# A change to a kernel

A Trainium2 kernel in raw Bass. Each change is traced through the code before it is run; then its result is given, and at the end why.

## The inputs

From the reference program:

~~~python
D_MODEL = 1024
BATCH = 1
SEQ = 512
DEPTH = 2
GRID_W = 64
CTX_LEN = 256
N_MIXERS = 2
N_ATT = (DEPTH + 1) // 2
N_RWKV = DEPTH // 2
HEAD_DIM = 64
ATT_Q_HEADS = D_MODEL // HEAD_DIM
ATT_KV_HEADS = ATT_Q_HEADS // 4
ATT_GROUP = ATT_Q_HEADS // ATT_KV_HEADS
WINDOW = 128
BLOCK = 128
ROPE_BASE = 10000.0
RWKV_HEADS = D_MODEL // HEAD_DIM
DECAY_LORA = 64
ICLR_LORA = 64
GATE_LORA = 128
D_FF = 4 * D_MODEL
NORM_EPS = 1e-6
GN_EPS = 64e-5
NEG_INF = -1e30
F32 = jnp.float32
PLE_DIM = 256
N_EVEN = (DEPTH + 1) // 2
N_ODD = DEPTH // 2
DA_HEADS = 4
DA_HEAD_DIM = 64
DA_V_DIM = 2 * DA_HEAD_DIM
DA_QK_WIDTH = DA_HEADS * 2 * DA_HEAD_DIM
DA_WIDTH = DA_HEADS * DA_V_DIM
HG_HEADS = 4
HG_KDIM = 128
HG_VDIM = 128
HG_KWIDTH = HG_HEADS * HG_KDIM
HG_WIDTH = HG_HEADS * HG_VDIM
HG_CHUNK = 64
DL_HEADS = 16
DL_HEAD_DIM = D_MODEL // DL_HEADS
DL_PAIRS = ((128, 1), (512, 4), (2048, 16))
FFN_DIM = 4 * D_MODEL
ROPE_THETA = 500000.0
ROT_DIM = 64 // 4
ALPHA = (2 * DEPTH) ** 0.25
def setup_inputs(seed=0):
    out = dict(first_inputs(seed))
    for name, value in second_inputs(seed + 1).items():
        if name != "x":
            out[name + "_2"] = value
    return out
def setup_inputs(seed=0):
    import zlib
    import numpy as np
    out = dict(_drawn_inputs(seed))
    spreads = {}
    factors = {'ada_b': 2.792,
     'att_q_gain': 8.0,
     'att_k_gain': 8.0,
     'att_sink': 8.0,
     'rwkv_w1': 5.484,
     'rwkv_w2': 5.829,
     'rwkv_gn_g': 3.213,
     'rwkv_gn_b': 46.947,
     'da_lambda_2': 5.601,
     'da_subln_g_2': 64.0,
     'hg_lb_logits_2': 26.859,
     'hg_norm_g_2': 64.0,
     'ple_norm_g_2': 4.297,
     'ln1_g_2': 4.101,
     'ln1_b_2': 4.279,
     'ln2_g_2': 4.182,
     'ln2_b_2': 4.528}
    for name, (base, spread) in spreads.items():
        noise = np.random.default_rng([zlib.crc32(name.encode()), seed]).standard_normal(out[name].shape)
        drawn = base * np.exp(spread * noise) if base else spread * noise
        out[name] = jnp.asarray(drawn.astype(out[name].dtype))
    for name, factor in factors.items():
        out[name] = (out[name] * factor).astype(out[name].dtype)
    return out
~~~

## The kernel

This version passes the check below. Parts that the changes do not touch are left out, as marked.

~~~python
from contextlib import ExitStack
import math
import numpy as np
import concourse.bass as bass
from concourse import mybir
P = 128
F32 = mybir.dt.float32
F32R = mybir.dt.float32r
ALU = mybir.AluOpType
ACT = mybir.ActivationFunctionType
AX = mybir.AxisListType
MUL, ADD, SUB, MAX, MIN = ALU.mult, ALU.add, ALU.subtract, ALU.max, ALU.min
T = 512
TC = 256
TT = T + TC
CH = 64
# ... lines 17 to 24 left out
    at = 0
# ... lines 26 to 36 left out
class Sig:
# ... lines 38 to 40 left out
    def up(self, *key, by=1):
        self.n += by
        assert not self.final or self.value[key] == self.n, (self.name, key)
        self.value[key] = self.n
        return self.sem, by
    def at(self, *key):
        assert not self.final or key in self.value, (self.name, key)
        return self.sem, self.value.get(key, 1)
    def all(self):
        return self.sem, max(self.value.values(), default=1)
    def now(self):
# ... lines 52 to 69 left out
        for kind, q in MLP_STEPS:
# ... lines 71 to 96 left out
def _units():
    out, of_panel, held = [], {}, {}
    started = {}
    for p, (_, stage, kc) in enumerate(PANELS):
# ... lines 101 to 103 left out
        nb = 2 if stage in ("feat", "odd") else 3
# ... lines 105 to 112 left out
def program(nc, ins, out_d, scratch):
    ctx = ExitStack()
    uid = [0]
    def alloc(stack, shape, dt=F32, name="t"):
        uid[0] += 1
        return stack.enter_context(nc.sbuf_tensor(f"{name}{uid[0]}", shape, dt))
    sigs = []
    def sig(name):
        sigs.append(Sig(ctx, nc, name))
        return sigs[-1]
    def after(e, *done):
        for s in done:
            e.wait_ge(*s.all())
    B = [ctx.enter_context(nc.psum_tensor(f"ps{i}", [P, 512], F32)) for i in range(8)]
    CST = alloc(ctx, [P, 5, P], name="cst")
# ... lines 128 to 137 left out
    ID, ONES, BONES = CST[:, 0, :], CST[:, 1, :], CST[:, 2, :]
# ... lines 139 to 147 left out
    BOTH = [MAIN, CTX]
# ... lines 149 to 170 left out
        p, kc, m, _, held, _ = UNITS[u]
# ... lines 172 to 178 left out
        p, kc, m, _, _, _ = UNITS[u]
# ... lines 180 to 282 left out
        def __init__(self, name, st, src, hi, lo, segs, layer, which, banks, order, room=None):
# ... lines 284 to 373 left out
    AUNITS = []
# ... lines 375 to 387 left out
        o, n, _ = BOTH[s]
# ... lines 389 to 584 left out
    NSM = alloc(st2, [P, 3, 4, 8], name="nsm")
# ... lines 586 to 595 left out
    def att_pe(e):
# ... lines 597 to 610 left out
        def out(n):
# ... lines 612 to 614 left out
            nb = len(blocks)
# ... lines 616 to 644 left out
    def att_act(e):
# ... lines 646 to 655 left out
        def soft(n):
            nb, s, sm = len(AUNITS[n][2]), S4[n % 3], NSM[:, n % 3, :, :]
# ... lines 658 to 703 left out
    def att_dve(e):
# ... lines 705 to 717 left out
        def maxima(n):
            g, q0, blocks, nw, mask = AUNITS[n]
            nb, s, sm = len(blocks), S4[n % 3], NSM[:, n % 3, :, :]
# ... lines 721 to 729 left out
        def soft(n):
            g, nb, s, sm = AUNITS[n][0], len(AUNITS[n][2]), S4[n % 3], NSM[:, n % 3, :, :]
# ... lines 732 to 768 left out
        def __init__(self, u0, mm, ac, dv, src, segs, add, tail, then, ready=None):
# ... lines 770 to 829 left out
    class Mlp:
        def __init__(self, stage, src, segs, st, HH, HL, gate, alpha, tick, norm, tail=None, then=(), bank_read=None):
# ... lines 832 to 855 left out
        def key(self, t):
            kind, q, m, s, u, f = self.tiles[t]
            return ("unit", u) if s == len(self.segs) - 1 else ("tile", t)
        def free(self, e, t):
            if t >= 0:
                kind, f = self.tiles[t][0], self.tiles[t][5]
# ... lines 862 to 978 left out
    def mlp0_dve(e):
        for i in range(18):
            n1.dve_step(e, i)
            if i == 1:
                dve_lo(e, mlp0.u0 + 1)
# ... lines 984 to 990 stand in the diff
    XX = alloc(stF, [P, 8, TT], name="xx")
    XMH, XML = alloc(stF, [P, 8, TT], F32R, "xmh"), alloc(stF, [P, 8, TT], F32R, "xml")
    BS = alloc(stF, [P, 8, T], name="bs")
    st3 = ExitStack()
    RS = alloc(st3, [P, TT], name="rs")
    st3.close()
    SCN = alloc(stF, [P, T], name="scn")
    MX = [alloc(stF, [P, TT], name="mx") for _ in range(2)]
    LR = [alloc(stF, [P, TT], name="lr"), alloc(stF, [64, TT], name="lr")]
# ... lines 1000 to 1005 stand in the diff
    XSAVE, ATS = scratch["xs"], scratch["at"]
    fn_ac, fn_dv = sig("fnorm_act"), sig("fnorm_dve")
    ft_mm, ft_ac, ft_dv = sig("feat_mm"), sig("feat_act"), sig("feat_dve")
    scn_in, x_out = sig("scn_in"), sig("x_saved")
    tm_out = [sig(f"tile{i}_stored") for i in range(12)]
    ft_po = sig("feat_pool")
# ... lines 1012 to 1017 stand in the diff
    MIXES = [(1, BOTH, 1, 0), (4, BOTH, 1, 1), (5, [MAIN], 2, 2), (0, [MAIN], 8, 4), (2, BOTH, 8, 12), (3, BOTH, 8, 20)]
    DECAYS = [(d, m, sg) for m in range(8) for sg in BOTH for d in range(2)]
    KV = [(m, s) for m in range(8) for s in range(2)]
    def fe_dst(idx, m, sg):
        o, n, _ = sg
        return FE[o // CH:(o + n) // CH, :, idx, m, :].rearrange("c p t -> p c t")
# ... lines 1024 to 1031 left out
    def alone(e, s):
        if s.n:
            e.wait_ge(*s.now())
    def feat_pe(e):
# ... lines 1036 to 1038 left out
        def tile(g, i, s):
            t = FT_ORDER.index((g, i, s))
            mu, segs, nu, u0 = MIXES[g]
            sg = segs[s]
            if t > 3:
                e.wait_ge(*ft_ac.at("evac", *FT_ORDER[t - 4]))
            u = FU + u0 + i
            hi, lo = unit(u)
            out = B[t % 4][:, 0:sg[1]]
            e.wait_ge(*w_lo.at(u))
            for k in range(8):
                xh, xl = XMH[:, k, sg[0]:sg[0] + sg[1]], XML[:, k, sg[0]:sg[0] + sg[1]]
                if i == 0 and s == 0:
                    e.wait_ge(*ft_dv.at("mix", g, k))
                e.matmul(out, hi[:, k, :], xh, start=k == 0, stop=False)
                e.matmul(out, lo[:, k, :], xh, start=False, stop=False)
                x = e.matmul(out, hi[:, k, :], xl, start=False, stop=k == 7)
                if i == nu - 1 and s == len(segs) - 1 and k < 7:
                    x.then_inc(*ft_mm.up("mixed", g, k))
            x.then_inc(*ft_mm.up(*ft_key(g, i, s)))
            if i == nu - 1 and s == len(segs) - 1:
                ft_mm.also("mixed", g, 7)
        def together(g):
            mu, segs, nu, u0 = MIXES[g]
            todo = [(i, s) for i in range(nu) for s in range(len(segs))]
            for i, s in todo:
                t = FT_ORDER.index((g, i, s))
                if t > 3:
                    e.wait_ge(*ft_ac.at("evac", *FT_ORDER[t - 4]))
            for k in range(8):
                e.wait_ge(*ft_dv.at("mix", g, k))
                for i, s in todo:
# ... lines 1071 to 1079 left out
                    if k == 7:
                        x.then_inc(*ft_mm.up(*ft_key(g, i, s)))
                if k < 7:
                    x.then_inc(*ft_mm.up("mixed", g, k))
            ft_mm.also("mixed", g, 7)
        def decay(q):
            d, m, (o, n, c) = DECAYS[q]
            rows = slice(64 * d, 64 * d + 64)
            if q == 0:
                e.wait_ge(*ft_ac.at("w2", 1))
            if q > 1:
                e.wait_ge(*ft_ac.at("dec", q - 2))
            e.matmul(B[4 + q % 2][:, 0:n], TM[10 + m // 4][rows, m % 4 * P:m % 4 * P + P], LR[0][rows, o:o + n],
                     start=True, stop=True).then_inc(*ft_mm.up("dec", q))
        def knorm(t):
            m, s = KV[t]
            o, n, _ = BOTH[s]
            e.wait_ge(*ft_po.at("ksq", t))
            if t > 0:
                e.wait_ge(*ft_dv.at("floor", t - 1))
            else:
                e.wait_ge(*ft_ac.at("dec", 31))
            e.matmul(B[4][:, 0:n], BONES, TM[4 * (t % 3) + 3][:, 0:n], start=True, stop=True).then_inc(*ft_mm.up("ksum", t))
        def rates(m):
            for s, (o, n, _) in enumerate(BOTH):
                if m > 0:
                    e.wait_ge(*ft_ac.at("at", m - 1, s))
                else:
                    e.wait_ge(*ft_ac.at("a2"))
                e.matmul(B[6 + s][:, 0:n], A2[:, m * P:m * P + P], LR[1][:, o:o + n], start=True,
                         stop=True).then_inc(*ft_mm.up("at", m, s))
        def bonus(m):
            e.wait_ge(*ft_dv.at("rk", m))
            if m > 0:
                e.wait_ge(*ft_ac.at("bonus", m - 1))
            else:
                e.wait_ge(*ft_ac.at("at", 7, 0))
            e.matmul(B[6][:, :], BONES, BS[:, m, :], start=True, stop=True).then_inc(*ft_mm.up("bonus", m))
# ... lines 1118 to 1123 left out
            rates(i)
        for t in range(18):
            if t < 16:
                tile(4, *KV[t])
            if 0 < t < 17:
# ... lines 1129 to 1136 stand in the diff
        for s, (o, n, c) in enumerate(BOTH):
            e.wait_ge(*n3.mm.at(s))
            e.activation(RS[:, o:o + n], B[6 + s][:, 0:n], ACT.Ln, scale=1.0 / 1024, bias=vec("e6")).then_inc(*fn_ac.up("ln", s))
            e.wait_ge(*fn_ac.at("ln", s))
            e.activation(RS[:, o:o + n], RS[:, o:o + n], ACT.Exp, scale=-0.5).then_inc(*fn_ac.up("r", s))
        for s, sg in enumerate(BOTH):
# ... lines 1143 to 1150 left out
        def mix(g, before=lambda k: None):
            mu, segs, nu, u0 = MIXES[g]
            a, z = segs[0][0], segs[-1][0] + segs[-1][1]
            for k in range(8):
                e.wait_ge(*ft_dv.at("mx", g, k))
                if g:
                    e.wait_ge(*ft_mm.at("mixed", g - 1, k))
                e.activation(XMH[:, k, a:z], MX[k % 2][:, a:z], ACT.Copy).then_inc(*ft_ac.up("mix", g, k))
# ... lines 1159 to 1163 left out
        def decays_in(k):
            if k == 2:
                for s, (o, n, c) in enumerate(BOTH):
                    e.wait_ge(*ft_mm.at(*ft_key(0, 0, s)))
# ... lines 1168 to 1171 left out
        def rates_in(k):
            if k == 2:
                for s, (o, n, c) in enumerate(BOTH):
                    e.wait_ge(*ft_mm.at(*ft_key(1, 0, s)))
# ... lines 1176 to 1179 left out
        def gates_in(k):
            if k in (2, 3):
                e.wait_ge(*ft_mm.at(*ft_key(2, k - 2, 0)))
# ... lines 1183 to 1193 left out
        e.activation(A2[:, :], RW[p % RING][0:64, 1024:2048], ACT.Copy).then_inc(*ft_ac.up("a2"))
        for h in range(2):
            e.activation(TM[10 + h], RW[p % RING][:, h * T:h * T + T], ACT.Copy).then_inc(*ft_ac.up("w2", h))
        e.wait_ge(*ft_dv.at("nb"))
        for i in range(8):
            e.wait_ge(*ft_mm.at(*ft_key(3, i, 0)))
            e.activation(BS[:, i, :], B[ft_bank(3, i, 0)][:, :], ACT.Copy).then_inc(*ft_ac.up("evac", 3, i, 0))
            nexthi(3, i)
            for q in range(4 * i, 4 * i + 4):
                d, m, (o, n, c) = DECAYS[q]
                j = 2 * (q % 4)
                e.wait_ge(*ft_mm.at("dec", q))
                if q > 3:
                    e.wait_ge(*ft_dv.at("scan", q - 4))
                e.activation(TM[j][:, 0:n], B[4 + q % 2][:, 0:n], ACT.Sigmoid,
                             bias=NB[:, 8 * d + m:8 * d + m + 1]).then_inc(*ft_ac.up("dec", q))
            for s, (o, n, c) in enumerate(BOTH):
                e.wait_ge(*ft_mm.at("at", i, s))
                if i:
                    e.wait_ge(*at_out[s].at(i - 1))
                e.activation(TM[8 + s][:, 0:n], B[6 + s][:, 0:n], ACT.Sigmoid, bias=NB[:, 16 + i:17 + i]).then_inc(
                    *ft_ac.up("at", i, s))
        mix(4)
        def krest(t):
# ... lines 1218 to 1222 left out
            e.activation(nr, nr, ACT.Ln).then_inc(*ft_ac.up("kln", t))
            e.wait_ge(*ft_ac.at("kln", t))
            e.activation(nr, nr, ACT.Exp, scale=-0.5, bias=vec("l10")).then_inc(*ft_ac.up("kinv", t))
        def kbonus(m):
            e.wait_ge(*ft_mm.at("bonus", m))
            e.activation(BS[:, m, :], B[6][:, :], ACT.Copy).then_inc(*ft_ac.up("bonus", m))
        for t in range(18):
            if t < 16:
# ... lines 1231 to 1233 left out
                e.wait_ge(*ft_mm.at(*ft_key(4, m, s)))
                tm_free_k(e, t, j)
                e.activation(TM[j][:, 0:n], B[ft_bank(4, m, s)][:, 0:n], ACT.Copy).then_inc(*ft_ac.up("evac", 4, m, s))
# ... lines 1237 to 1243 left out
        for t in range(16):
# ... lines 1245 to 1247 left out
            e.wait_ge(*ft_mm.at(*ft_key(5, m, s)))
            tm_free_v(e, t)
            e.activation(TM[i][:, 0:n], B[ft_bank(5, m, s)][:, 0:n], ACT.Copy).then_inc(*ft_ac.up("evac", 5, m, s))
            if s == 1:
                nexthi(5, m)
    def tm_free_k(e, t, j):
        if t > 2:
            if j % 4 < 3:
                e.wait_ge(*tm_out[j].at("k", t - 3))
# ... lines 1257 to 1264 left out
        elif j < 8:
            q = max(x for x in range(32) if 2 * (x % 4) == j - j % 2)
            if j % 2:
                e.wait_ge(*tm_out[j].at(q))
            else:
                e.wait_ge(*ft_dv.at("scan", q))
        else:
            e.wait_ge(*ft_mm.at("dec", 31))
# ... lines 1273 to 1279 stand in the diff
        k = max(x for x in range(16) if x % 3 == i // 4)
        if i % 4 < 3:
            e.wait_ge(*tm_out[i].at("k", k))
        if i % 4 == 0 and KV[k][1] == 0:
            e.wait_ge(*ft_dv.at("rkk", k))
# ... lines 1285 to 1288 left out
    def feat_dve(e):
# ... lines 1290 to 1308 left out
        e.tensor_copy(NB[:, 0:24], VEC[:, a:a + 24]).then_inc(*ft_dv.up("nb"))
        def low(g, k):
            segs = MIXES[g][1]
            a, z = segs[0][0], segs[-1][0] + segs[-1][1]
            e.wait_ge(*ft_ac.at("mix", g, k))
            e.tensor_tensor(XML[:, k, a:z], MX[k % 2][:, a:z], XMH[:, k, a:z].bitcast(F32),
                            SUB).then_inc(*ft_dv.up("mix", g, k))
        def mix(g, before=lambda k: None):
# ... lines 1317 to 1348 left out
        for i in range(8):
            nextlo(3, i)
            for q in range(4 * i, 4 * i + 4):
                d, m, (o, n, c) = DECAYS[q]
                j = 2 * (q % 4)
                e.wait_ge(*ft_ac.at("dec", q))
                if q > 3:
                    e.wait_ge(*tm_out[j + 1].at(q - 4))
# ... lines 1357 to 1359 left out
        def kfloor(t):
            n = BOTH[KV[t][1]][1]
            e.wait_ge(*ft_mm.at("ksum", t))
            e.tensor_scalar(TM[4 * (t % 3) + 3][:, 0:n], B[4][:, 0:n], 1e-24, 2.0 ** 20, MAX,
                            MUL).then_inc(*ft_dv.up("floor", t))
        def krest(t):
# ... lines 1366 to 1368 left out
            e.wait_ge(*ft_ac.at("kinv", t))
# ... lines 1370 to 1383 left out
        for t in range(18):
            if 0 < t < 17:
                kfloor(t - 1)
            if t < 16:
# ... lines 1388 to 1391 left out
                e.wait_ge(*ft_ac.at("evac", 4, m, s))
                e.tensor_scalar(TM[j + 1][:, 0:n], TM[j][:, 0:n], vec("kk", m), None, MUL).then_inc(*ft_dv.up("kk", t))
                if s == 1:
                    nextlo(4, m)
            if 0 < t < 17:
                if t - 1 == 0:
# ... lines 1398 to 1403 stand in the diff
                nextlo(5, m)
            else:
# ... lines 1406 to 1411 stand in the diff
            tm_free_k(e, t, j + 3)
            e.wait_ge(*ft_dv.at("kk", t))
            alone(e, ft_po)
            e.tensor_tensor(TM[j + 3][:, 0:n], TM[j + 1][:, 0:n], TM[j + 1][:, 0:n], MUL).then_inc(*ft_po.up("ksq", t))
    def feat_sp(e):
# ... lines 1417 to 1419 left out
        for i in range(8):
            sp_panels(e, min(PIDX["r", 0] + (i + 4) // 2, PIDX["kr", 0] + 1))
            e.wait_ge(*ft_ac.at("evac", 3, i, 0))
            e.dma_start(fe_dst(1, i, MAIN), BS[:, i, :].rearrange("p (c t) -> p c t", t=CH)).then_inc(*r_out.up(i, by=16))
            for q in range(4 * i, 4 * i + 4):
# ... lines 1425 to 1427 left out
                e.dma_start(fe_dst(0 if d == 0 else 5, m, sg), TM[j + 1][:, 0:n].rearrange(
                    "p (c t) -> p c t", t=CH)).then_inc(*tm_out[j + 1].up(q, by=16))
            for s, (o, n, _) in enumerate(BOTH):
                e.wait_ge(*ft_ac.at("at", i, s))
                e.dma_start(ATS[i, :, o:o + n], TM[8 + s][:, 0:n]).then_inc(*at_out[s].up(i, by=16))
        def rates(t):
# ... lines 1434 to 1438 left out
            else:
                e.wait_ge(*ft_dv.at("scan", 31))
                e.wait_ge(*ft_mm.at("dec", 31))
# ... lines 1442 to 1444 left out
        for t in range(16):
# ... lines 1446 to 1448 left out
            for idx, x, done in ((3, 1, "kkn"), (4, 2, "b"), (2, 0, "kmod")):
                e.wait_ge(*ft_dv.at(done, t))
                e.dma_start(fe_dst(idx, m, BOTH[s]), TM[j + x][:, 0:n].rearrange(
                    "p (c t) -> p c t", t=CH)).then_inc(*tm_out[j + x].up("k", t, by=16))
            if t < 13:
                rates(t + 3)
        for t in range(16):
# ... lines 1456 to 1464 stand in the diff
    stC.close()
    IA, IR, IT = scratch["ia"], scratch["ir"], scratch["it"]
    stL = ExitStack()
    LATE = alloc(stL, [P, 12320], name="late")
    CM = alloc(stL, [P, 2, P], name="cm")
    def late(at, *shape):
        x = LATE[:, at:at + math.prod(shape)]
        return x.rearrange("p (a b) -> p a b", a=shape[0]) if len(shape) == 2 else x.rearrange(
            "p (a b c) -> p a b c", a=shape[0], b=shape[1])
# ... lines 1474 to 1480 stand in the diff
    stW = ExitStack()
    MG = alloc(stW, [P, 2, P], name="mg")
    ML = alloc(stW, [P, 2, 2, CH], name="ml")
    EYE = alloc(stW, [P, 16, 16], name="eye")
# ... lines 1485 to 1491 left out
    UV = [[x_room[0], x_room[1]], [x_room[2], x_room[3]]]
# ... lines 1493 to 1505 left out
    sn_mm, sn_ac, sn_dv = [[sig(f"scan_{x}{d}") for d in range(2)] for x in ("mm", "act", "dve")]
    sn_po = sig("scan_pool")
    sn_ld, sn_y, sn_x = [[sig(f"scan_{x}{d}") for d in range(2)] for x in ("in", "y_stored", "inv_in")]
    sn_v = [[sig(f"scan_v{d}_{j}") for j in range(2)] for d in range(2)]
    sn_d = [sig(f"scan_decays_in{d}") for d in range(2)]
    rd_bo, rd_y = sig("bonus_in"), [sig(f"y_in{d}") for d in range(2)]
    sn_a, sn_g, sn_r = sig("blocks_out"), sig("blocks_in"), sig("inverses_out")
    sn_set, sn_tab, sn_zero, x_back = sig("scan_set"), sig("scan_tables"), sig("scan_zeroed"), sig("x_back")
    CHUNKS = [[8, 9, 10, 11] + list(range(8)), [11, 10, 9, 8] + list(range(7, -1, -1))]
    NCH = 12
    MID = CH // 2 - 1
    def is_main(i):
        return i >= 4
    def is_late(i):
        return i >= NCH - 2
# ... lines 1521 to 1530 stand in the diff
                yield "z", BOTHD, i, 1
                yield "q4", BOTHD, i, 1
            if new:
                yield "g", (1,), i + 2, 4
            if now:
                yield "x4", BOTHD, i, 2
                yield "q5", BOTHD, i, 1
            if new:
                yield "bt", (0,), i + 2, 2
# ... lines 1540 to 1553 stand in the diff
            if is_main(i):
                yield "y", (0,), i, 0
                yield "y", (1,), i, 0
    BOTHD = (0, 1)
    SEGS = list(scan_order())
    STILES = [("y" if seg == "ys" else seg, d, i, k) for seg, ds, i, n in SEGS for d in ds for k in range(n)]
    TURNS = [tile for tile in STILES if tile[0] != "y"]
    SPLACE = {tile: n for n, tile in enumerate(TURNS)}
    def sbank(*tile):
        return B[tile[1]] if tile[0] == "y" else B[2 + SPLACE[tile] % 6]
    def sbank_free(e, *tile):
        if tile[0] == "y":
            if tile[2] > 4:
# ... lines 1567 to 1581 stand in the diff
        return t[d, par].rearrange("(h b) n -> h (b n)", b=4)[:, 0:CH * CH].rearrange("h (s t) -> s h t", t=CH)
    def side(h, d):
        return half(h % 2 ^ d)
    def scan_pe(e):
        scan_start(e)
        def place(d, i):
            return AR[d][i % 3], GG[d][i % 3], UV[d][i % 2], XT[d][i % 2]
        def g(d, i):
            ar, bk, n2 = AR[d][i % 3], BK[d], 2 if is_main(i) else 1
            e.wait_ge(*sn_dv[d].at("tilde", i))
            e.wait_ge(*sn_ac[d].at("b2", i))
            for hf in range(2):
                for j in range(4):
                    for par in range(2):
                        h, rows = 8 * hf + 2 * j + par, half(par)
                        x = e.matmul(sbank("g", d, i, 2 * hf + par)[:, j * P:j * P + n2 * CH],
                                     bk[rows, h // 2, par:par + 2, :].rearrange("p a t -> p (a t)"),
                                     ar[rows, h // 2, 0:n2, :].rearrange("p a t -> p (a t)"), start=True, stop=True)
                x.then_inc(*sn_mm[d].up("g", i, hf))
        def bt(d, i):
            for j in range(8):
                for par in range(2):
                    x = e.transpose(sbank("bt", d, i, par)[:, j * CH:j * CH + CH],
# ... lines 1605 to 1616 stand in the diff
                    e.wait_ge(*sn_x[d].at("xa", i, 1))
                else:
                    e.wait_ge(*sn_dv[d].at("x4", i, 0))
            for j in range(8):
                for d in range(2):
                    for h in (2 * j, 2 * j + 1):
                        x = e.matmul(sbank(seg, d, i, 0)[side(h, d), j * CH:j * CH + CH],
                                     GG[d][i % 3][half(h % 2), h, 0:CH], XA[d][half(h % 2), j, :], start=True, stop=True)
                    if j == 7:
                        x.then_inc(*sn_mm[d].up(seg, i))
        def x4(i):
            for d in range(2):
                e.wait_ge(*sn_dv[d].at("q4", i, 0))
# ... lines 1630 to 1642 left out
        def x5(i):
            for d in range(2):
                e.wait_ge(*sn_dv[d].at("q5", i, 0))
                e.wait_ge(*sn_dv[d].at("x4", i, 1))
                for h in range(16):
                    rows, col = side(h, d), h // 2 * CH
                    x = e.matmul(sbank("x5", d, i, 0)[rows, col:col + CH], QQ[d][rows, h // 2, :],
                                 XT[d][i % 2][rows, h // 2, :], start=True, stop=True)
# ... lines 1651 to 1657 stand in the diff
                    for h in (2 * j, 2 * j + 1):
                        oth = half(1 - h % 2)
                        x = e.matmul(sbank("z", d, i, 0)[side(h, d), j * CH:j * CH + CH], G[oth, h, 0:CH], uv[oth, h, :],
                                     start=j == 0, stop=False)
                    if j == 7:
                        x.then_inc(*sn_mm[d].up("zv", i))
            for d in range(2):
                e.wait_ge(*(sn_dv[d].at("state", i - 1) if i else sn_set.at("s", d)))
# ... lines 1666 to 1674 left out
        def u(i):
            for d in range(2):
                e.wait_ge(*sn_ac[d].at("z", i, 0))
                e.wait_ge(*sn_dv[d].at("x5", i, 0))
# ... lines 1679 to 1686 left out
        def ys(i):
            for j in range(8):
                for d in range(2):
# ... lines 1690 to 1693 left out
                    if j == 7:
                        x.then_inc(*sn_mm[d].up("ys", i))
        def uready(d, i):
            e.wait_ge(*sn_ac[d].at("u", i, 0))
            e.wait_ge(*sn_dv[d].at("u", i, 0))
        def s(d, i):
            uready(d, i)
            e.wait_ge(*sn_ac[d].at("bt", i, 1))
            for h in range(16):
                x = e.matmul(sbank("s", d, i, 0)[half(h % 2), h // 2 * CH:h // 2 * CH + CH], BT[d][i % 3][:, h, :],
                             UV[d][i % 2][:, h, :], start=True, stop=True)
            x.then_inc(*sn_mm[d].up("s", i))
        def y(d, i):
            if i == NCH - 1:
                uready(d, i)
            e.wait_ge(*sn_mm[d].at("ys", i))
            for h in range(16):
# ... lines 1711 to 1717 stand in the diff
                for k in range(n):
                    sbank_free(e, "y" if seg == "ys" else seg, d, i, k)
            if seg in single:
                single[seg](ds[0], i)
            elif seg in both:
                both[seg](i)
            else:
                q(seg, i)
    def chunk_done(e, d, i):
        e.wait_ge(*sn_mm[d].at("y" if is_main(i) else "s", i))
    def scan_act(e):
# ... lines 1729 to 1734 left out
        def gates(d, i):
            e.wait_ge(*sn_dv[d].at("f", i))
            if i > 0:
                e.wait_ge(*sn_dv[d].at("tilde", i - 1))
            e.activation(EP[d][:, :, :], EM[d][:, :, :], ACT.Exp, scale=-DECAY).then_inc(*sn_ac[d].up("ep", i))
            e.activation(EM[d][:, :, :], EM[d][:, :, :], ACT.Exp, scale=DECAY).then_inc(*sn_ac[d].up("em", i))
        def b2(d, i):
            e.wait_ge(*sn_dv[d].at("b", i))
# ... lines 1743 to 1758 stand in the diff
                e.wait_ge(*sn_mm[d].at("u", i - 1))
            e.activation(ZZ[d][:, :, :], fl(sbank("z", d, i, 0)), ACT.Copy).then_inc(*sn_ac[d].up("z", i, 0))
        def u(d, i):
            e.wait_ge(*sn_mm[d].at("u", i))
            e.activation(UV[d][i % 2][half(0), 0:16:2, :], fl(sbank("u", d, i, 0))[half(0), :, :], ACT.Copy).then_inc(
                *sn_ac[d].up("u", i, 0))
        def y(d, i):
            e.wait_ge(*sn_mm[d].at("y", i))
            if is_late(i):
                late_free(e)
                e.activation(YA[d][:, CHUNKS[d][i], :, :], fl(sbank("y", d, i, 0)), ACT.Copy).then_inc(
                    *sn_ac[d].up("y", i, 0))
                return
            if i > 4:
                e.wait_ge(*sn_y[d].at(i - 1))
            e.activation(YY[d][:, :, :], fl(sbank("y", d, i, 0)), ACT.Copy).then_inc(*sn_ac[d].up("y", i, 0))
        def bt(d, i):
            e.wait_ge(*sn_mm[d].at("bt", i))
# ... lines 1777 to 1823 stand in the diff
    def scan_dve(e):
        scan_start(e)
        e.memset(ZERO[:, :], 0.0).then_inc(*sn_set.up("zero"))
        for d in range(2):
            e.memset(SS[d][:, :, :], 0.0).then_inc(*sn_set.up("s", d))
        e.scalar_tensor_tensor(out=CM[:, 0, :], in0=BONES, scalar=-1.0 / 64, in1=ID, op0=MUL,
# ... lines 1830 to 1834 left out
        def gates(d, i):
            D = LD[d][:, 4 * d, :, :]
            F = EM[d]
            e.wait_ge(*sn_d[d].at(i))
            if i > 0:
                e.wait_ge(*sn_dv[d].at("tilde", i - 1))
            e.tensor_scalar(F[:, :, 0:1], D[:, :, MID:MID + 1], -1.0, None, MUL).then_inc(*sn_dv[d].up("f0", i))
            e.tensor_tensor(F[:, :, 1:CH + 1], D, D[:, :, MID:MID + 1].broadcast_to([P, 8, CH]), SUB).then_inc(
                *sn_dv[d].up("f", i))
        def tilde(d, i, part):
# ... lines 1845 to 1847 left out
            past, now = slice(0, CH), slice(1, CH + 1)
# ... lines 1849 to 1851 left out
            if part == "keys":
                e.wait_ge(*sn_ac[d].at("em", i))
                e.wait_ge(*sn_ld[d].at(i))
                if i > 0:
                    e.wait_ge(*sn_mm[d].at("bt", i - 1))
                    e.wait_ge(*sn_ac[d].at("b2", i - 1))
                e.tensor_tensor(bk[:, :, 0, :], gb, b, MUL).then_inc(*sn_dv[d].up("b", i))
                e.tensor_tensor(bk[:, :, 1, :], gb, k, MUL).then_inc(*sn_dv[d].up("k", i))
                return
            if i > 2:
                e.wait_ge(*sn_mm[d].at("ys" if is_main(i - 3) else "z", i - 3))
            e.tensor_tensor(ar[:, :, 0, :], ga, kk, MUL).then_inc(*sn_dv[d].up("a", i))
            if is_main(i):
                e.tensor_tensor(ar[:, :, 1, :], gr, r, MUL).then_inc(*sn_dv[d].up("r", i))
            first, last = (down[:, :, 0], up[:, :, CH]) if d == 0 else (up[:, :, CH], down[:, :, 0])
            e.tensor_copy(fx[:, 0, :], first).then_inc(*sn_dv[d].up("fx0", i))
            e.tensor_copy(fx[:, 1, :], last).then_inc(*sn_dv[d].up("tilde", i))
        def u(d, i):
            e.wait_ge(*sn_mm[d].at("u", i))
            e.tensor_copy(UV[d][i % 2][half(1), 1:16:2, :], fl(sbank("u", d, i, 0))[half(1), :, :]).then_inc(
                *sn_dv[d].up("u", i, 0))
        def grown(d, i):
            if i:
                e.wait_ge(*sn_dv[d].at("state", i - 1))
            e.tensor_tensor(GS[d][:, :], FX[d][i % 3][:, 1, :], FX[d][(i + 1) % 3][:, 0, :], MUL).then_inc(
                *sn_dv[d].up("gs", i))
        def s(d, i):
            S, g = SS[d], GS[d]
            e.wait_ge(*sn_mm[d].at("s", i))
            if is_main(i):
                e.wait_ge(*sn_mm[d].at("ys", i))
            e.tensor_tensor(S[:, :, :], S[:, :, :], fl(sbank("s", d, i, 0)), ADD).then_inc(*sn_dv[d].up("s", i, 0))
            e.wait_ge(*sn_dv[d].at("gs", i))
            e.wait_ge(*sn_dv[d].at("s", i, 0))
            e.tensor_tensor(S[:, :, :], S[:, :, :], g[:, :].unsqueeze(2).broadcast_to([P, 8, CH]), MUL).then_inc(
                *sn_dv[d].up("state", i))
        def g(d, i):
# ... lines 1889 to 1894 left out
            for hf in range(2):
                e.wait_ge(*sn_mm[d].at("g", i, hf))
# ... lines 1897 to 1924 left out
        for i in range(-3, NCH):
            now, new, next_ = i >= 0, 0 <= i + 2 < NCH, i + 3 < NCH
# ... lines 1927 to 1982 left out
    def scan_sp(e):
# ... lines 1984 to 2024 left out
        for i in range(-3, NCH):
            new, next_ = 0 <= i + 2 < NCH, 0 <= i + 1 < NCH
# ... lines 2027 to 2275 left out
    class Ffn:
# ... lines 2277 to 2298 left out
        def load(self, e):
            e.dma_start(self.PT[:, :, :], ins[f"p{self.l}"].rearrange("p (k t) -> p k t", k=2)).then_inc(
                *self.ein.up("p", by=16))
            e.dma_start(self.W[:, :], ins["w"][PIDX["pp", self.l]]).then_inc(*self.ein.up("w", by=16))
# ... lines 2303 to 2548 left out
    def even_pe(e):
# ... lines 2550 to 2578 left out
        def turned(n):
            h, qb = DUNITS[n]
            S = S2[n % 3]
            if n > 0:
                e.wait_ge(*da_ac.at("pt", n - 1))
            e.wait_ge(*da_dv.at("prob", n))
            for b in range(qb + 1):
                x = e.transpose(B[4][:, b * P:b * P + P], S[:, 0, b * P:b * P + P], ID)
            x.then_inc(*da_mm.up("tr", n))
# ... lines 2588 to 2621 left out
        def head(h, s):
            x_ = h % 2
            QP, KP, QO, KS = HW[h]
            def intra(c):
                A, b = AAS[x_][c // 2 % 2], hbank(h, "a", c)
                r0, c0, hf = 64 * (c % 2), c * CH, CH // 2
# ... lines 2628 to 2818 left out
    def even_dve(e):
# ... lines 2820 to 2933 left out
        def head(h, s):
# ... lines 2935 to 2938 left out
            def intra(c):
                A, bk = AAS[x][c // 2 % 2], hbank(h, "a", c)
                r0, hf = 64 * (c % 2), CH // 2
# ... lines 2942 to 3067 left out
        def tile(t):
            if t > 1:
                e.wait_ge(*od_ac.at("tile", t - 2))
            x = hsrc(OXH, OXL, MAIN)
            pe_tile(e, OU + t, B[5 + t % 2][:, :], x if t else ffn0.tail.parts(e, 0, x)).then_inc(*od_mm.up("unit", OU + t))
# ... lines 3073 to 3119 left out
        for kind, i in OSTEPS:
# ... lines 3121 to 3138 left out
        def tile(t):
            e.wait_ge(*od_mm.at("unit", OU + t))
            if od_before(t) >= 0:
                e.wait_ge(*od_mm.at("turn", od_before(t)))
                if not is_v(t):
                    e.wait_ge(*od_dv.at("rope", od_before(t)))
            dst = OVT[t % 2] if is_v(t) else OTQ[2 * (t % 2)]
            e.activation(dst[:, :], B[5 + t % 2][:, :], ACT.Copy).then_inc(*od_ac.up("tile", t))
            act_hi(e, OU + t + 2)
# ... lines 3148 to 3166 left out
        for kind, i in OSTEPS:
# ... lines 3168 to 3231 left out
        for kind, i in OSTEPS:
# ... lines 3233 to 3488 left out
def kernel(**inputs):
# ... lines 3490 to 3492 left out
    nc = _bacc.Bacc("TRN2", target_bir_lowering=False, num_devices=1, dynamic_dma_scratch_size=1024)
    dt = mybir.dt.float32
    ins = {}
    for name, a in arrays.items():
# ... lines 3497 to 3503 stand in the diff
        "ia": nc.dram_tensor("s_ia", (2, 2, 32, 1040), dt, kind="Internal").ap(),
        "ir": nc.dram_tensor("s_ir", (2, 2, 32, 1040), dt, kind="Internal").ap(),
        "it": nc.dram_tensor("s_it", (2, 2, 32, 1040), dt, kind="Internal").ap(),
        "ys": nc.dram_tensor("s_ys", (2, 8, P, 8 * CH), dt, kind="Internal").ap(),
    }
    out = nc.dram_tensor("out_0", (P, 8 * T), dt, kind="ExternalOutput").ap()
    program(nc, ins, out, scratch)
# ... lines 3511 to 3514 left out
~~~

## The check

Each version is built for the chip and then run in the instruction-level simulator with its race detector on. The run must end, and the outputs must be finite and agree with the reference within bounds. A version can fail by a data race, a semaphore race, a deadlock, NaN or inf, wrong values, a read of memory that it has not written, or a refusal by the build. The simulator fills memory that was never written with NaN and refuses most reads of bytes that still belong to an earlier tile.

## Change 1, to the kernel above

~~~diff
--- before.py
+++ after.py
@@ -984,7 +984,7 @@
             if i == 11:
                 dve_lo(e, mlp0.u0 + 2)
         mlp0.dve(e)
-    FE, BON, YS = scratch["fe"], scratch["bon"], scratch["ys"]
+    FE, VTM, BON, YS = scratch["fe"], scratch["vt"], scratch["bon"], scratch["ys"]
     stF = ExitStack()
     split_buffers("feat", stF, 1)
     H = alloc(stF, [P, 8, TT], name="h")
@@ -1000,6 +1000,7 @@
     A2 = alloc(stF, [64, 1024], name="a2")
     AT = [alloc(stF, [P, T], name="at"), SCN[:, :], LR[0][:, 0:T]]
     NB = alloc(stF, [P, 24], name="nb")
+    VS = [alloc(stF, [P, 4, P], name="vs") for _ in range(3)]
     stF.close()
     TM = [X[:, i, :] for i in range(8)]
     TM += [CR[:, 2 * i:2 * i + 2, :].rearrange("p a b -> p (a b)") for i in range(4)]
@@ -1012,6 +1013,7 @@
     at_out = [sig(f"rates{s}_stored") for s in range(2)]
     at_in = [sig(f"rates{j}_in") for j in range(3)]
     r_out, bon_out = sig("r_stored"), sig("bonus_stored")
+    vs_out = [sig(f"v{i}_stored") for i in range(3)]
     unit_done["feat"] = ft_mm
     FU = FIRST["feat"]
     raw_read[PIDX["loraB"]] = (ft_ac, ("w2", 1))
@@ -1129,8 +1131,19 @@
                 knorm(t - 1)
             if t > 2 and KV[t - 3][1] == 0:
                 bonus(KV[t - 3][0])
-        for t in range(16):
-            tile(5, *KV[t])
+        def turned(t):
+            m, s = KV[t]
+            e.wait_ge(*ft_ac.at("evac", 5, m, s))
+            if t > 1:
+                e.wait_ge(*ft_dv.at("vs", t - 2))
+            for j in range(BOTH[s][1] // P):
+                x = e.transpose(B[4 + t % 2][:, j * P:j * P + P], TM[t % 12][:, j * P:j * P + P], ID)
+            x.then_inc(*ft_mm.up("turned", t))
+        for t in range(17):
+            if t < 16:
+                tile(5, *KV[t])
+            if t > 0:
+                turned(t - 1)
     def feat_act(e):
         after(e, mlp0.mm, mlp0.dv, ad_dv)
         act_hi(e, FU)
@@ -1273,7 +1286,7 @@
     def tm_free_v(e, t):
         i = t % 12
         if t > 11:
-            e.wait_ge(*tm_out[i].at("v", t - 12))
+            e.wait_ge(*ft_mm.at("turned", t - 12))
             if KV[t - 12][1] == 0:
                 e.wait_ge(*ft_dv.at("bon", KV[t - 12][0]))
             return
@@ -1398,6 +1411,14 @@
                     e.wait_ge(*r_out.at(7))
                 krest(t - 1)
         mix(5)
+        def turned(t):
+            m, s = KV[t]
+            nb = BOTH[s][1] // P
+            e.wait_ge(*ft_mm.at("turned", t))
+            if t > 2:
+                e.wait_ge(*vs_out[t % 3].at(t - 3))
+            e.tensor_copy(VS[t % 3][:, 0:nb, :], B[4 + t % 2][:, 0:nb * P].rearrange("p (b n) -> p b n", n=P)).then_inc(
+                *ft_dv.up("vs", t))
         for t in range(16):
             m, s = KV[t]
             if s == 1:
@@ -1406,6 +1427,9 @@
                 e.wait_ge(*ft_ac.at("evac", 5, m, s))
                 e.wait_ge(*ft_ac.at("bonus", m))
                 e.tensor_tensor(BS[:, m, :], BS[:, m, :], TM[t % 12][:, :], MUL).then_inc(*ft_dv.up("bon", m))
+            if t > 0:
+                turned(t - 1)
+        turned(15)
     def feat_pool(e):
         for t in range(16):
             n, j = BOTH[KV[t][1]][1], 4 * (t % 3)
@@ -1456,9 +1480,12 @@
             m, s = KV[t]
             n = BOTH[s][1]
             sp_panels(e, PIDX["vr", 0] + min(3, (m + 5) // 2))
-            e.wait_ge(*ft_ac.at("evac", 5, m, s))
-            e.dma_start(fe_dst(6, m, BOTH[s]), TM[t % 12][:, 0:n].rearrange(
-                "p (c t) -> p c t", t=CH)).then_inc(*tm_out[t % 12].up("v", t, by=16))
+            o = BOTH[s][0]
+            e.wait_ge(*ft_dv.at("vs", t))
+            for par in range(2):
+                e.dma_start(VTM[par, o:o + n, m * CH:m * CH + CH].rearrange("(b p) n -> p b n", p=P),
+                            VS[t % 3][:, 0:n // P, par * CH:par * CH + CH]).then_inc(
+                                *vs_out[t % 3].up(*((t,) if par else (t, "even")), by=16))
             if s == 0:
                 e.wait_ge(*ft_dv.at("bon", m))
                 e.dma_start(BON[:, m, :], BS[:, m, :]).then_inc(*bon_out.up(m, by=16))
@@ -1474,7 +1501,6 @@
     LD = [late(2560 * d, 5, 8, CH) for d in range(2)]
     EP = [late(5120 + 520 * d, 8, CH + 1) for d in range(2)]
     EM = [late(6160 + 520 * d, 8, CH + 1) for d in range(2)]
-    VV = [[late(7200 + 1024 * d + 512 * j, 8, CH) for j in range(2)] for d in range(2)]
     BK = [late(9248 + 1536 * d, 8, 3, CH) for d in range(2)]
     YA = [late(4096 * d, 8, 8, CH) for d in range(2)]
     BO = late(8192, 8, T)
@@ -1521,10 +1547,10 @@
     def late_free(e):
         for d in range(2):
             e.wait_ge(*sn_dv[d].at("tilde", NCH - 1))
-            e.wait_ge(*sn_mm[d].at("v", NCH - 1, 1))
+            e.wait_ge(*sn_mm[d].at("bt", NCH - 1))
     def scan_order():
         for i in range(-2, NCH):
-            now, new, next_ = i >= 0, i + 2 < NCH, 0 <= i + 1 < NCH
+            now, new = i >= 0, i + 2 < NCH
             if new:
                 yield "g", (0,), i + 2, 4
             if now:
@@ -1540,14 +1566,10 @@
                 yield "bt", (1,), i + 2, 2
             if now:
                 yield "x5", BOTHD, i, 1
-            if next_:
-                yield "v", (0,), i + 1, 2
             if is_main(i):
                 yield "ys", BOTHD, i, 1
             if now:
                 yield "u", BOTHD, i, 1
-            if next_:
-                yield "v", (1,), i + 1, 2
             if 0 <= i < NCH - 1:
                 yield "s", (0,), i, 1
                 yield "s", (1,), i, 1
@@ -1567,15 +1589,15 @@
                 e.wait_ge(*sn_ac[tile[1]].at("y", tile[2] - 1, 0))
         elif SPLACE[tile] >= 6:
             seg, d, i, k = TURNS[SPLACE[tile] - 6]
-            if seg in ("bt", "v", "z", "u"):
+            if seg in ("bt", "z", "u"):
                 e.wait_ge(*sn_ac[d].at(seg, i, k))
-            if seg not in ("bt", "v", "z"):
+            if seg not in ("bt", "z"):
                 e.wait_ge(*sn_dv[d].at(seg, i, k))
     def half(par):
         return slice(64 * par, 64 * par + 64)
     fl = lambda b: b[:, :].rearrange("p (a t) -> p a t", t=CH)
     def scan_start(e):
-        after(e, ft_mm, ft_ac, ft_dv, ft_po, r_out, bon_out, *tm_out)
+        after(e, ft_mm, ft_ac, ft_dv, ft_po, r_out, bon_out, *(x for i, x in enumerate(tm_out) if i % 4 < 3), *vs_out)
     def blocks(t):
         return t.rearrange("d a p n -> (d a p) n")[:, 0:16 * CH].rearrange("p (i t) -> p i t", t=CH)[:, :, 0:16]
     def heads(t, d, par):
@@ -1605,12 +1627,6 @@
                                     BK[d][half(par), j, par:par + 2, :].rearrange("p a t -> p (a t)"),
                                     ID[half(par), 64 * par:64 * par + 64])
             x.then_inc(*sn_mm[d].up("bt", i))
-        def v(d, i):
-            e.wait_ge(*sn_v[d][i % 2].at(i))
-            for hf in range(2):
-                for j in range(4):
-                    x = e.transpose(sbank("v", d, i, hf)[0:64, j * P:j * P + P], VV[d][i % 2][:, 4 * hf + j, :], ID)
-                x.then_inc(*sn_mm[d].up("v", i, hf))
         def q(seg, i):
             for d in range(2):
                 if seg == "q4":
@@ -1651,7 +1667,7 @@
                 x.then_inc(*sn_mm[d].up("x5", i))
         def z(i):
             for d in range(2):
-                e.wait_ge(*sn_ac[d].at("v", i, 1))
+                e.wait_ge(*sn_v[d][i % 2].at(i))
             for j in range(8):
                 for d in range(2):
                     ar, G, uv, xt = place(d, i)
@@ -1711,7 +1727,7 @@
                 x = e.matmul(sbank("y", d, i, 0)[side(h, d), h // 2 * CH:h // 2 * CH + CH], UV[d][i % 2][:, h, :],
                              GG[d][i % 3][:, h, CH:P], start=False, stop=h > 13)
             x.then_inc(*sn_mm[d].up("y", i))
-        single = {"g": g, "bt": bt, "v": v, "s": s, "y": y}
+        single = {"g": g, "bt": bt, "s": s, "y": y}
         both = {"x4": x4, "x5": x5, "z": z, "u": u, "ys": ys}
         for seg, ds, i, n in SEGS:
             for d in ds:
@@ -1743,16 +1759,22 @@
             if i > 0:
                 e.wait_ge(*sn_mm[d].at("bt", i - 1))
             e.activation(BK[d][:, :, 2, :], BK[d][:, :, 0, :], ACT.Copy).then_inc(*sn_ac[d].up("b2", i))
+        def load_decays(d, i):
+            if i > 0:
+                e.wait_ge(*sn_dv[d].at("tilde", i - 1))
+            e.dma_start(LD[d][:, 4 * d, :, :], FE[CHUNKS[d][i], :, 5 * d, :, :]).then_inc(*sn_d[d].up(i, by=16))
         def load(d, i):
             c, first = CHUNKS[d][i], 1 if CHUNKS[d][i] < 8 else 2
             if i > 0:
                 e.wait_ge(*sn_dv[d].at("tilde", i - 1))
-            e.dma_start(LD[d][:, 4 * d, :, :], FE[c, :, 5 * d, :, :]).then_inc(*sn_d[d].up(i, by=16))
             e.dma_start(LD[d][:, first - d:5 - d, :, :], FE[c, :, first:5, :, :]).then_inc(*sn_ld[d].up(i, by=16))
         def load_v(d, i):
             if i > 1:
-                e.wait_ge(*sn_mm[d].at("v", i - 2, 1))
-            e.dma_start(VV[d][i % 2][:, :, :], FE[CHUNKS[d][i], :, 6, :, :]).then_inc(*sn_v[d][i % 2].up(i, by=16))
+                chunk_done(e, d, i - 2)
+            for par in range(2):
+                c = CHUNKS[d][i]
+                e.dma_start(UV[d][i % 2][half(1 - par), par:16:2, :], VTM[par, c * CH:c * CH + CH, :].rearrange(
+                    "t (h n) -> t h n", n=CH)).then_inc(*sn_v[d][i % 2].up(*((i,) if par else (i, "even")), by=16))
         def z(d, i):
             e.wait_ge(*sn_mm[d].at("z", i))
             if i > 0:
@@ -1777,47 +1799,34 @@
             for par in range(2):
                 e.activation(BT[d][i % 3][:, par:16:2, :], fl(sbank("bt", d, i, par)), ACT.Copy).then_inc(
                     *sn_ac[d].up("bt", i, par))
-        def v(d, i):
-            for hf in range(2):
-                src = sbank("v", d, i, hf)[0:64, :].rearrange("p (j a c) -> p j a c", j=4, a=2)
-                e.wait_ge(*sn_mm[d].at("v", i, hf))
-                e.activation(UV[d][i % 2][0:64, 8 * hf + 1:8 * hf + 8:2, :], src[:, :, 1, :], ACT.Copy).then_inc(
-                    *sn_ac[d].up("vo", i, hf))
-                e.activation(UV[d][i % 2][64:128, 8 * hf:8 * hf + 8:2, :], src[:, :, 0, :], ACT.Copy).then_inc(
-                    *sn_ac[d].up("v", i, hf))
-        load(0, 0)
-        load(1, 0)
+        load_decays(0, 0)
+        load_decays(1, 0)
         for i in range(-3, NCH):
             new, next_ = 0 <= i + 2 < NCH, i + 3 < NCH
             if i >= 0:
                 z(0, i)
                 z(1, i)
             if next_:
+                load(0, i + 3)
                 gates(0, i + 3)
                 gates(1, i + 3)
+                load(1, i + 3)
             if new:
                 bt(0, i + 2)
                 bt(1, i + 2)
             if next_:
                 b2(0, i + 3)
             if 0 <= i + 1 < NCH:
-                if i > 0:
-                    chunk_done(e, 0, i - 1)
-                    chunk_done(e, 1, i - 1)
-                v(0, i + 1)
+                load_v(0, i + 1)
+                load_v(1, i + 1)
             for d in range(2):
                 if i >= 0:
                     u(d, i)
-            if 0 <= i + 1 < NCH:
-                v(1, i + 1)
             if next_:
                 b2(1, i + 3)
             if i + 4 < NCH:
-                load(0, i + 4)
-                load(1, i + 4)
-            if 0 <= i + 3 < NCH:
-                load_v(0, i + 3)
-                load_v(1, i + 3)
+                load_decays(0, i + 4)
+                load_decays(1, i + 4)
             for d in range(2):
                 if is_main(i):
                     y(d, i)
@@ -3497,7 +3506,8 @@
         ins[name] = nc.dram_tensor("in_" + name, a.shape, dt, kind="ExternalInput").ap()
     ins["w"] = nc.dram_tensor("in_w", (NPANELS, P, 2048), dt, kind="ExternalInput").ap()
     scratch = {
-        "fe": nc.dram_tensor("s_fe", (12, P, 7, 8, CH), dt, kind="Internal").ap(),
+        "fe": nc.dram_tensor("s_fe", (12, P, 6, 8, CH), dt, kind="Internal").ap(),
+        "vt": nc.dram_tensor("s_vt", (2, TT, 8 * CH), dt, kind="Internal").ap(),
         "at": nc.dram_tensor("s_at", (8, P, TT), dt, kind="Internal").ap(),
         "bon": nc.dram_tensor("s_bon", (P, 8, T), dt, kind="Internal").ap(),
         "xs": nc.dram_tensor("s_xs", (P, 8, T), dt, kind="Internal").ap(),
~~~

### Trace

1. The hunks in order.
 - Names: `VTM` joins scratch; `VS` is three [P,4,P] tiles (2 KiB per partition each); `vs_out` is three semaphores.
 - `feat_pe`: `turned(t)` transposes TM[t%12] into B[4+t%2], one tile behind `tile(5)`.
 - `tm_free_v`: the wait moves from the v store to `turned`.
 - `feat_dve`: PSUM to VS[t%3]. `feat_sp`: two stores per tile into VTM.
 - Scan: VV, `v` tiles and their evacuations go. `late_free`, `sbank_free`, `scan_start` and `z` are edited. `load` is split in two, and `load_v` becomes two DMAs into UV.
 - DRAM: fe shrinks to 6 indices; vt is (2, 768, 512).

2. Layout. At t=0 (m=0, main) four blocks give B[4][token, 128 channels], and at t=1 (ctx) two blocks give B[5]. VS[p,b,n] holds token 128b+p, channel n. The store of `par*CH:par*CH+CH` to `VTM[par, o:o+n, m*CH:m*CH+CH]` under "(b p) n -> p b n" places head 2m+par at column 64m. Shapes are [128,4,64] both sides, or [128,2,64] for ctx. The load reads 64 tokens by 8 heads into `UV[...][half(1 - par), par:16:2, :]`. The removed code put odd heads (`src[:, :, 1, :]`) in rows 0:64 and even heads in 64:128; par=1 gives half(0) and par=0 gives half(1). These match, and `z` reads `uv[oth, h, :]`, with even h in half(1).

3. Are B[4] and B[5] free at t=0 and 1? B[5] was last read by ACT at decay 31, and PE waited for `dec` 31 in `knorm(0)`. B[4] was last read by DVE in `kfloor(15)`. PE waits `evac 5,0,0`, which ACT issues after its k loop; the start of ACT's `krest` is left out, but its visible Ln works in place on `nr`, after the DVE floor in the data flow. For t>1, `ft_dv.at("vs", t - 2)` covers the DVE read of that bank. Tile(5) uses the rotating t%4 banks and bonus uses B[6], so no bank is shared.

4. TM reuse. ACT at t=12 overwrites TM[0]. Its readers are transpose 0 (awaited) and `bon` 0 (awaited because s is 0). At t=13, TM[1] was a ctx tile, which only the transpose read. The store no longer reads TM, so both guards suffice.

5. VS and its semaphores. DVE at t=3 waits `vs_out[0].at(0)`, which is the value after both DMAs, 32. The stores of t=3 are issued only after `vs` 3, hence after that wait, so no later increment can fill the count. The key `(t, "even")` is never awaited. The Trainium skill page on DMA warns about two DMAs in flight sharing a semaphore; here the only wait is for the sum of both, which needs every increment.

6. Can feat cycle? At iteration 5 DVE runs `nextlo(5,2)`, then `turned(4)`, which waits stores of t=1. SP at t=4 issues its panels before waiting `vs` 4, up to offset 3, enough for a unit two ahead. A panel load that waits on that `nextlo` is not held by `turned(4)`, because `nextlo` precedes `turned(4)` in DVE. PE's `turned(4)` waits `vs` 2. At the end, `turned(15)` follows the loop and SP takes `vs` 15 last. No cycle appears.

7. `scan_start` drops tm_out[3], [7] and [11]. Number 11 has no increment now: decay stores use 1,3,5,7 and k stores use j..j+2. An `all()` on it would wait for 1, so dropping it is necessary. Numbers 3 and 7 still carry decay stores. Pool calls `tm_free_k(e, t, j + 3)` at t=0 and 1, whose branch for odd j below 8 awaits their last store, and `ft_po` is in `scan_start`. The order is kept. `*vs_out` covers both VTM completeness before loads and reuse of VS bytes.

8. UV writes. `load_v(d, i)` waits `chunk_done(i-2)`: the last PE reader, `s` for ctx chunks and `y` for main ones, in an in-order matmul queue. For i=0 and 1 nothing earlier in scan uses UV, and `scan_start` covers the old TM contents. ACT's `u` writes even heads in half(0) and DVE's odd heads in half(1), disjoint from the DMA. `z(i)` waits `sn_v[d][i % 2].at(i)`, both DMAs; the next increment of that semaphore follows chunk i finishing, so it stays unambiguous.

9. Split loads. `load_decays(d,0)` is issued before the loop. At i=-3 ACT issues `load(0,0)`, `gates(0,0)`, `gates(1,0)`, `load(1,0)`. DVE `f` needs only the decays, so `gates(1,0)` does not need `load(1,0)`. Even if DVE takes direction 0's tilde first, its inputs are issued. The decay slot is 0 for d=0 and 4 for d=1, outside 1:5 or 0:4. Both loads keep the tilde i-1 wait. FE indices reach 5, inside 6.

10. Bank rotation without v. A full iteration takes g0×4, z×2, q4×2, g1×4, x4×4, q5×2, bt0×2, bt1×2, x5×2, u×2, s×2: 28 turns. Six back: u waits bt0, s waits bt1, the next g0 waits x5 and u, z waits s. Could u awaiting ACT's `bt` deadlock? ACT issues z, gates, bt, then u; bt precedes anything needing PE's u. Its gates need the decays loaded in the preceding iteration. `load_v(i+1)` waits for chunk i-1, whose y precedes PE's z(i). At i=-1 there are 12 turns, and z(0) then waits bt1, which ACT evacuated. At i=10 (no g or bt), u waits x4 and s waits q5, both earlier DVE work. The list closes without a cycle.

11. Late overlays. YA covers 0 to 8192 and BO 8192 to 12288. The VV readers vanish. LD, EP and EM are released by tilde 11; BK, read by g and bt, by bt 11, after g 11 in PE order. Both directions are awaited.

12. Legality and space. The transposes are fp32 SBUF to PSUM, DVE makes the copy, and no DMA touches PSUM. VS adds 6 KiB per partition and `vs_out` three semaphores; the printed lines form neither total. Left-out references to the old `v` keys cannot be checked.

13. Weighing. No fault was found. The riskiest new access is the DMA into UV beside PE reads, closed by `chunk_done(e, d, i - 2)` and the `sn_v` wait in `z`. What remains is SBUF space or semaphore count. The forecast is a pass.

Verdict before the run: it passes the check (chance of passing: 84 in 100).

### Result

The version passed the check. It also gave the right result on a Trainium2 chip.

## Why change 1 passed

A near version deadlocked:

~~~text
DeadlockException: Deadlock detected!
simulate(): machine quiescent with 5 timeline(s) still parked — deadlock:
  Core 0: PE is stuck at I-8011 (EventSemaphore, just before kernel.py:1619): tile11_stored (Sem156) is 0 and must be >= 1. Nothing found on this core adds to it.
  Core 0: SP is stuck at I-37273 (EventSemaphore, just before kernel.py:1996): tile11_stored (Sem156) is 0 and must be >= 1. Nothing found on this core adds to it.
  Core 0: PL is stuck at I-35865 (EventSemaphore, just before kernel.py:1978): tile11_stored (Sem156) is 0 and must be >= 1. Nothing found on this core adds to it.
[cut]
~~~

From that version to this one:

~~~diff
--- before.py
+++ after.py
@@ -1598,5 +1598,5 @@
     fl = lambda b: b[:, :].rearrange("p (a t) -> p a t", t=CH)
     def scan_start(e):
-        after(e, ft_mm, ft_ac, ft_dv, ft_po, r_out, bon_out, *tm_out, *vs_out)
+        after(e, ft_mm, ft_ac, ft_dv, ft_po, r_out, bon_out, *(x for i, x in enumerate(tm_out) if i % 4 < 3), *vs_out)
     def blocks(t):
         return t.rearrange("d a p n -> (d a p) n")[:, 0:16 * CH].rearrange("p (i t) -> p i t", t=CH)[:, :, 0:16]
~~~

The version holds where the v stores were moved. In the old kernel `tm_out[11]` was incremented only by `tm_out[t % 12].up("v", t, by=16)`, at t=11. The k stores reach numbers 0 to 2, 4 to 6 and 8 to 10, and the decay stores reach 1, 3, 5 and 7. The change removes the v increment and stores through `vs_out` instead, so number 11 gets none.

`Sig.all()` uses `default=1`, so waiting on a signal that was never raised demands a value of 1. The near version kept `*tm_out` in `scan_start`. Its message says exactly that: `tile11_stored` "is 0 and must be >= 1", with nothing adding to it, and it names PE, SP and PL. The passing line, `*(x for i, x in enumerate(tm_out) if i % 4 < 3), *vs_out`, leaves number 11 out and waits for the new stores.

It also leaves out 3 and 7, which still carry decay stores. Those stores are ordered through the Pool's `tm_free_k(e, t, j + 3)` at t=0 and 1 and the `ft_po` wait.

The deciding rule is in the code (`default=1`) and is confirmed by the message.

The trace in hindsight. The forecast was right. Step 7 decided it: it found that `tm_out[11]` has no increment, that `all()` would wait for 1, and that 3 and 7 are still covered. Step 3 took an indirect path for B[4], through a partly left-out `krest`. The printed `ft_dv.at("mix", g, k)` wait in `tile(5, 0, 0)` closes it directly, because DVE issues `mix(5)` after `kfloor(15)`. Step 6 on panel loads and step 8 on `scan_start` in ACT rested on left-out lines. The result settles the doubts of step 12: space, semaphore count and stale `v` keys. Step 13 named the UV loads as the riskiest access and not the end-of-stage wait that the near version broke.

To carry over. When a change moves stores to new semaphores, recount which old semaphores still get an increment. Check each collective wait over the old list, above all where an empty signal defaults to a wait for 1.
